# A change to a kernel

A Trainium2 kernel in raw Bass. Each change is traced through the code before it is run; then its result is given, and at the end why.

## The inputs

From the reference program:

~~~python
D_MODEL = 1024
BATCH = 1
SEQ = 256
DEPTH = 2
CHUNK = 64
HEAD_DIM = 64
ATTN_WIDTH = D_MODEL // 2
RWKV_WIDTH = D_MODEL - ATTN_WIDTH
N_Q_HEADS = ATTN_WIDTH // HEAD_DIM
N_KV_HEADS = 2
GQA_GROUP = N_Q_HEADS // N_KV_HEADS
KV_WIDTH = N_KV_HEADS * HEAD_DIM
WINDOW = 128
WINDOW_CHUNKS = WINDOW // CHUNK
N_RWKV_HEADS = RWKV_WIDTH // HEAD_DIM
DECAY_LORA = max(32, int(round(1.8 * D_MODEL ** 0.5 / 32)) * 32)
AAA_LORA = max(32, int(round(1.8 * D_MODEL ** 0.5 / 32)) * 32)
GATE_LORA = max(32, int(round(0.6 * D_MODEL ** 0.8 / 32)) * 32)
RWKV_LNX_EPS = 64e-5
PEER_HEADS = 8
PEER_TOPK = 16
N_SUBKEYS = 128
N_EXPERTS = N_SUBKEYS * N_SUBKEYS
PEER_HALF = 128
PEER_TOKEN_BLOCK = 128
PLE_DIM = 256
NORM_EPS = 1e-6
NEG_INF = -1e30
OFF_Q = 0
OFF_K = OFF_Q + ATTN_WIDTH
OFF_V = OFF_K + KV_WIDTH
OFF_RWKV = OFF_V + KV_WIDTH
RWKV_IN = 3 * RWKV_WIDTH + DECAY_LORA + AAA_LORA + GATE_LORA
IN_WIDTH = OFF_RWKV + RWKV_IN
kernel_name = "hybrid_swa_rwkv7_peer_block"
~~~

The reference program's inputs, by name, type and shape:

~~~text
x: float32 [1, 256, 1024]
p: float32 [2, 1, 256, 256]
norm_mix: float32 [2, 1024]
w_in: float32 [2, 1024, 2592]
b_in: float32 [2, 2592]
attn_sinks: float32 [2, 8]
attn_out_norm: float32 [2, 512]
rwkv_mu: float32 [2, 1824]
rwkv_w0: float32 [2, 512]
rwkv_w_up: float32 [2, 64, 512]
rwkv_a0: float32 [2, 512]
rwkv_a_up: float32 [2, 64, 512]
rwkv_g_up: float32 [2, 160, 512]
rwkv_k_k: float32 [2, 512]
rwkv_k_a: float32 [2, 512]
rwkv_r_k: float32 [2, 8, 64]
rwkv_lnx_w: float32 [2, 512]
rwkv_lnx_b: float32 [2, 512]
w_out: float32 [2, 1024, 1024]
norm_ffn: float32 [2, 1024]
peer_wq: float32 [2, 1024, 2048]
peer_keys: float32 [2, 2, 128, 128]
peer_u: float32 [2, 16384, 1024]
peer_v: float32 [2, 16384, 1024]
norm_ple: float32 [2, 1024]
ple_proj: float32 [2, 256, 1024]
ple_gate: float32 [2, 1024, 1024]
norm_final: float32 [1024]
~~~

## The kernel

This version passes the check below. Parts that the changes do not touch are left out, as marked.

~~~python
from contextlib import ExitStack
import numpy as np
import concourse.bass as bass
from concourse import mybir
F32 = mybir.dt.float32
F32R = mybir.dt.float32r
U32 = mybir.dt.uint32
ALU = mybir.AluOpType
ACT = mybir.ActivationFunctionType
AX = mybir.AxisListType
P = 128
DEPTH, SEQ, D = 2, 256, 1024
TB = SEQ // P
KT = D // P
CHUNK, HD, NH, NKV = 64, 64, 8, 2
NCHUNK = SEQ // CHUNK
EPS, LNX_EPS = 1e-6, 64e-5
EXP_MINUS_HALF = float(np.exp(-0.5))
SLOPES = [float(2.0 ** (-8.0 * (h + 1) / NH)) for h in range(NH)]
RW_TILES, IN_TILES = 15, 21
T_LORA, T_GATE, T_Q, T_K, T_V = 12, 13, 15, 19, 20
PH, TOPK, NSUB = 8, 16, 128
HC = 2 * PH
SLOTS = PH * TOPK
NQ = 4
QT = NSUB // NQ
HELD = 2 * QT
GROUP = 8
NGROUPS = SEQ // GROUP
A_FIRST, A_SECOND, A_TOP = 24, 40, 48
RING, SLABW = 4, 2048
S_IN, S_LORA, S_OUT, S_WQ, S_PEER, S_GATE, S_PLE, S_ALL = 0, 11, 12, 16, 24, 152, 156, 160
S_UV, S_VV = S_PEER + HELD // 2, S_PEER + HELD // 2 + HELD
U_ALL, V_ALL, U_PRE, V_PRE = 156, 155, 23, 22
C_GMIX, C_GFFN, C_GPLE, C_BIN, C_MU = 0, 8, 16, 24, 45
C_W0, C_A0, C_KK, C_KA, C_RK, C_LNW, C_LNB, C_AN, C_SINK, C_KEYS = 60, 64, 68, 72, 76, 80, 84, 88, 92, 100
NVEC = C_KEYS + 2 * NSUB
K_ID, K_ONES, K_PMASK, K_LMASK, K_RESET, K_DIST0, K_DIST1, K_IOTA, K_IOTA16 = 0, 128, 256, 512, 1280, 1536, 1664, 1920, 2048
NCONST = 2064
LEVELS = 6
def fills(layer, n):
    per_layer = S_ALL // RING - (1 if n % RING else 0)
    return layer * per_layer + n // RING + 1
class Tile:
    def __init__(self, layer, slab, part, count):
        self.layer, self.slab, self.part, self.count = layer, slab, part, count
def projection_tile(layer, stage, k):
    slab, u, v = {"in": (S_IN, 0, 0), "out": (S_OUT, 11, 10), "wq": (S_WQ, 15, 14), "ple": (S_GATE, U_PRE + NSUB, V_PRE + NSUB)}[stage]
    return Tile(layer, slab + k // 2, k % 2, layer * (V_ALL if k % 2 else U_ALL) + (v if k % 2 else u) + k // 2)
def hybrid_encoder(nc, x, w_slabs, peer_slabs, vecs, consts, p_t, g_final, out):
    with ExitStack() as ctx:
        def sem(name):
            return ctx.enter_context(nc.semaphore(name))
        first = (nc.sbuf_base + 31) // 32 * 8
        def place(name, at, shape, dt=F32):
            return nc.alloc_sbuf_tensor_at(name, [P] + shape, dt, offset=4 * (first + at))
        xres = place("xres", 0, [TB, D])
        hTh = place("hTh", 2048, [KT, SEQ], F32R)
        hTl = place("hTl", 4096, [KT, SEQ], F32R)
        ring = place("ring", 6144, [RING, SLABW])
        cst = place("cst", 14336, [NCONST])
        vec = place("vec", 16400, [DEPTH, NVEC])
# ... lines 63 to 65 left out
        M = 19424
        UH = place("UH", M, [2, D], F32R)
        UL = place("UL", M + 2048, [2, D], F32R)
        VH = place("VH", M + 4096, [2, D], F32R)
        VL = place("VL", M + 6144, [2, D], F32R)
        R = M + 8192
# ... lines 72 to 91 left out
        X = place("X", M + 4096, [TB * NH, P])
        XT = place("XT", M + 6144, [TB * NH, P])
        PX = place("PX", M + 8192, [TB * NH, P])
# ... lines 95 to 115 left out
        ST = place("ST", R + 20480, [2, 4, P])
# ... lines 117 to 120 left out
        GA = place("GA", R, [HELD, SEQ])
        WH = place("WH", R + 16384, [2, SEQ], F32R)
        WL = place("WL", R + 16896, [2, SEQ], F32R)
# ... lines 124 to 141 left out
        PS = ctx.enter_context(nc.psum_tensor("PS", [P, 8, 512], F32))
# ... lines 143 to 155 left out
        part_hi, part_lo, part_used = ((sem("u" + n), sem("v" + n)) for n in ("_hi", "_lo", "_used"))
# ... lines 157 to 177 left out
        hot2_made, hots_made, spread_ps, gated = (sem(n) for n in ("hot2_made", "hots_made", "spread_ps", "gated"))
        ga_ready, w_hi, w_lo, peer_ps = (sem(n) for n in ("ga_ready", "w_hi", "w_lo", "peer_ps"))
        sgm_ready, ple_sum = (sem(n) for n in ("sgm_ready", "ple_sum"))
        out_ready, out_done = sem("out_ready"), sem("out_done")
        dve_step, act_step, pool_step = sem("dve_step"), sem("act_step"), sem("pool_step")
        block = ctx.enter_context(nc.Block())
        def raw(slab, part):
            return ring[:, slab % RING, part * D:(part + 1) * D]
        high, low = (UH, VH), (UL, VL)
        u0 = [U_ALL * L + U_PRE for L in range(DEPTH)]
        v0 = [V_ALL * L + V_PRE for L in range(DEPTH)]
        @block.sync
        def _(sp):
            sp.dma_start(xres[:], x).then_inc(in_x, 16)
            sp.dma_start(cst[:], consts).then_inc(in_c, 16)
            sp.dma_start(vec[:], vecs).then_inc(in_v, 16)
            def load(layer, n, src):
                sp.dma_start(ring[:, n % RING, :], src).then_inc(filled[n % RING], 16)
            def wait_split(part, count):
                sp.wait_ge(part_lo[part], count)
            def wait_free(L, n):
                before, Lb = (n - RING, L) if n >= RING else (S_GATE + n if n else S_PLE, L - 1)
                if Lb < 0:
                    return
                if before == S_LORA:
                    sp.wait_ge(lora_ps, 3 * (Lb + 1))
                elif before == S_LORA - 1:
                    wait_split(0, projection_tile(Lb, "in", IN_TILES - 1).count + 1)
                elif before < S_PEER:
                    stage, k = ("in", before) if before < S_LORA else ("out", before - S_OUT) if before < S_WQ else ("wq", before - S_WQ)
                    wait_split(1, projection_tile(Lb, stage, 2 * k + 1).count + 1)
                elif before >= S_GATE:
                    wait_split(1, projection_tile(Lb, "ple", 2 * (before - S_GATE) + 1).count + 1)
                else:
                    wait_split(1, v0[L] + NSUB - 2 * (S_GATE - 1 - before))
            for L in range(DEPTH):
                for n in range(S_PEER + RING):
                    wait_free(L, n)
                    load(L, n, w_slabs[L, n] if n < S_PEER else peer_slabs[L, n - S_PEER])
                    if L == 0 and n == RING - 1:
                        sp.dma_start(praw[:], p_t).then_inc(in_p, 16)
                with sp.Fori(0, (S_UV - S_PEER) // RING) as i:
                    for j in range(RING):
                        wait_split(0, u0[L] + 2 * (RING * i + j) + 2)
                        load(L, j, peer_slabs[L, RING * i + (j + RING)])
                with sp.Fori(0, (S_VV - S_UV) // RING) as i:
                    for j in range(RING):
                        wait_split(1, v0[L] + RING * i + (j + 1))
                        load(L, j, peer_slabs[L, RING * i + (j + S_UV - S_PEER + RING)])
                with sp.Fori(0, (S_GATE - S_VV) // RING - 1) as i:
                    for j in range(RING):
                        wait_split(1, v0[L] + HELD + 2 * (RING * i + j) + 2)
                        load(L, j, peer_slabs[L, RING * i + (j + S_VV - S_PEER + RING)])
                for n in range(S_GATE, S_PLE + 1):
                    wait_free(L, n)
                    load(L, n, w_slabs[L, S_PEER + n - S_GATE])
            sp.wait_ge(ple_sum, DEPTH)
            sp.dma_start(gfin[:], g_final).then_inc(in_g, 16)
            sp.wait_ge(out_ready, TB)
            sp.dma_start(out, obuf[:]).then_inc(out_done, 16)
            sp.wait_ge(out_done, 16)
        @block.gpsimd
        def _(pool):
            pool.memset(zeros[:], 0.0).then_inc(zeros_made, 1)
            pool.wait_ge(in_c, 16)
            for L in range(DEPTH):
                for lv in range(LEVELS):
                    pool.wait_ge(prod_ready, 16 * (L + 1))
                    if lv >= 2:
                        pool.wait_ge(m_ps, 4 * LEVELS * L + 4 * (lv - 1))
                        pool.wait_ge(xm_ready, 4 * LEVELS * L + 4 * (lv - 1))
                    mask = cst[:, K_LMASK + lv * P:K_LMASK + (lv + 1) * P].unsqueeze(1).broadcast_to([P, 16, P])
                    pool.tensor_tensor(Mt[:, lv % 2], prods[:, :, 0:P], mask, ALU.mult).then_inc(mt_ready, 1)
        @block.scalar
        def _(act):
            steps = [0]
            def link(ins):
                steps[0] += 1
                ins.then_inc(act_step, 1)
                act.wait_ge(act_step, steps[0])
            def split(tile):
                if tile.count >= 2:
                    act.wait_ge(part_used[tile.part], tile.count - 1)
                act.wait_ge(filled[tile.slab % RING], 16 * fills(tile.layer, tile.slab))
                act.copy(high[tile.part][:, tile.count % 2], raw(tile.slab, tile.part)).then_inc(part_hi[tile.part], 1)
            def norm(r, xs_ready, gain):
                act.wait_ge(x_ready, xs_ready) if xs_ready else act.wait_ge(in_x, 16)
                for tb in range(TB):
                    act.activation(xn[:, tb], xres[:, tb], ACT.Square, accum_out=ssq[:, tb:tb + 1]).then_inc(sumsq, 1)
                act.wait_ge(mean_sq, r + 1)
                act.activation(rstd, ssq, ACT.Sqrt).then_inc(rms, 1)
                if gain is None:
                    return
                for k in range(KT):
                    act.wait_ge(xT_ps, 4 * r + k // 2 + 1)
                    act.activation(hTh[:, k], PS[:, k // 2, (k % 2) * SEQ:(k % 2 + 1) * SEQ], ACT.Identity, scale=gain[:, k:k + 1]).then_inc(hT_hi, 1)
            act.wait_ge(in_v, 16)
            for L in range(DEPTH):
                V = vec[:, L]
# ... lines 277 to 374 left out
                for n in range(8):
                    act.wait_ge(psc_ps, 8 * L + n + 1)
                    act.copy(sc[:, n // 4, 4 * (n % 4):4 * (n % 4) + 4], PS[:, n].rearrange("p (a b) -> p a b", a=4)).then_inc(psc_ready, 1)
                def split_tile(part, count, parity, place, half, fill):
                    act.wait_ge(part_used[part], count - 1)
                    act.wait_ge(filled[place], fill)
                    act.copy(high[part][:, parity], ring[:, place, half * D:(half + 1) * D]).then_inc(part_hi[part], 1)
                def gelu(place, j):
                    act.activation(GA[:, bass.ds(place, 1)], PS[:, 6 + j % 2:7 + j % 2, 0:SEQ], ACT.Gelu).then_inc(ga_ready, 1)
                def split_u(e0_8, j):
                    place = j // 2 % RING
                    split_tile(0, u0[L] + j + e0_8, (u0[L] + j) % 2, place, j % 2, 16 * fills(L, S_PEER + j // 2) + (16 // 8) * e0_8)
                def split_w(s, j):
                    act.wait_ge(part_used[1], v0[L] - 1 + s)
                    act.copy(WH[:, j % 2:j % 2 + 1], GA[:, bass.ds(s, 1)]).then_inc(w_hi, 1)
                split_u(0, 0)
                split_u(0, 1)
                for lo, hi in ((0, A_FIRST // 8), (A_FIRST // 8, A_SECOND // 8)):
                    with act.Fori(lo, hi) as i:
                        for j in range(8):
                            split_u(8 * i, j + 2)
                            gelu(8 * i + j, j)
                    tb = 0 if lo == 0 else 1
                    act.wait_ge(bd_ready, TB * L + tb + 1)
                    act.activation(slot[:, 2, tb], slot[:, 2, tb], ACT.Exp).then_inc(bexp_ready, 1)
                for e in range(A_SECOND, A_TOP):
                    split_u((e + 2) // 8 * 8, (e + 2) % 8)
                    gelu(e, e)
                act.wait_ge(slot_ps, L + 1)
                act.copy(sT[:, 0:2, 0:SEQ], PS[:, 4].rearrange("p (a b) -> p a b", a=2))
                act.copy(sT[:, 0:2, SEQ:], PS[:, 4].rearrange("p (a b) -> p a b", a=2)[:, :, 0:GROUP])
                act.copy(sT[:, 2, 0:SEQ], PS[:, 5, 0:SEQ])
                act.copy(sT[:, 2, SEQ:], PS[:, 5, 0:GROUP]).then_inc(slot_T, 1)
                with act.Fori(A_TOP // 8, HELD // 8 - 1) as i:
                    for j in range(8):
                        split_u(8 * i, j + 2)
                        gelu(8 * i + j, j)
                for j in range(6):
                    split_u(HELD - 8, j + 2)
                    gelu(HELD - 8 + j, j)
                def split_uv(i, j, part):
                    base = (u0[L] + HELD if part == 0 else v0[L]) + j
                    split_tile(part, RING * i + base, base % 2, j % RING, part, 16 * fills(L, S_UV + j) + 16 * i)
                def split_vv(i, j):
                    base = v0[L] + HELD + j
                    split_tile(1, 8 * i + base, base % 2, j // 2 % RING, j % 2, 16 * fills(L, S_VV + j // 2) + 16 * i)
                for j in range(2):
                    split_uv(0, j, 0)
                    gelu(HELD - 2 + j, j)
                split_uv(0, 0, 1)
                act.wait_ge(gated, NGROUPS * (NQ * L + 1))
                split_w(0, 0)
                def split_w_late(place, j):
                    act.wait_ge(part_used[1], v0[L] + HELD - 1 + place)
                    act.copy(WH[:, j % 2:j % 2 + 1], GA[:, bass.ds(place, 1)]).then_inc(w_hi, 1)
                def step(i, j):
                    s = RING * i + j
                    split_uv(i, j + 1, 1)
                    split_uv(i, j + 2, 0)
                    act.wait_ge(w_lo, NSUB * L + 1 + s)
                    gelu(s, j)
                    act.wait_ge(gated, NGROUPS * NQ * L + NGROUPS + 1 + s)
                    split_w(s + 1, j + 1)
                with act.Fori(0, HELD // RING - 1) as i:
                    for j in range(RING):
                        step(i, j)
                for s in range(HELD - RING, HELD):
                    if s < HELD - 1:
                        split_uv(s // RING, s % RING + 1, 1)
                    else:
                        split_vv(0, 0)
                    if s < HELD - 2:
                        split_uv(s // RING, s % RING + 2, 0)
                    else:
                        act.wait_ge(part_used[0], u0[L] + HELD + s + 1)
                    act.wait_ge(w_lo, NSUB * L + 1 + s)
                    gelu(s, s)
                    act.wait_ge(gated, NGROUPS * NQ * L + NGROUPS + 1 + s)
                    if s < HELD - 1:
                        split_w(s + 1, s + 1)
                    else:
                        split_w_late(0, 0)
                for lo, hi in ((0, QT // 8), (QT // 8, HELD // 8 - 1)):
                    with act.Fori(lo, hi) as i:
                        for j in range(8):
                            split_vv(i, j + 1)
                            if lo == 0:
                                act.wait_ge(gated, NGROUPS * (NQ * L + 3) + 1 + 8 * i + j)
                            split_w_late(8 * i + (j + 1), j + 1)
                for j in range(7):
# ... lines 465 to 477 left out
        def _(dve):
            steps = [0]
            def link(ins):
                steps[0] += 1
                ins.then_inc(dve_step, 1)
                dve.wait_ge(dve_step, steps[0])
            def mean_square(r):
                dve.wait_ge(sumsq, TB * (r + 1))
                dve.tensor_scalar(ssq, ssq, 1.0 / D, EPS, ALU.mult, ALU.add).then_inc(mean_sq, 1)
                dve.wait_ge(rms, r + 1)
                link(dve.reciprocal(rstd, rstd))
            def split(tile):
                dve.wait_ge(part_hi[tile.part], tile.count + 1)
                dve.tensor_tensor(low[tile.part][:, tile.count % 2], raw(tile.slab, tile.part),
                                  high[tile.part][:, tile.count % 2].bitcast(F32), ALU.subtract).then_inc(part_lo[tile.part], 1)
            def norm(r, gain):
                mean_square(r)
                for tb in range(TB):
                    dve.tensor_scalar(xn[:, tb], xres[:, tb], rstd[:, tb:tb + 1], None, ALU.mult).then_inc(xn_ready, 1)
                for k in range(KT):
                    dve.wait_ge(hT_hi, KT * r + k // 2 * 2 + 2)
                    dve.scalar_tensor_tensor(hTl[:, k], PS[:, k // 2, (k % 2) * SEQ:(k % 2 + 1) * SEQ], gain[:, k:k + 1],
                                             hTh[:, k].bitcast(F32), ALU.mult, ALU.subtract).then_inc(hT_lo, 1)
            def bc(col, n):
                return col.unsqueeze(2).broadcast_to([P, col.shape[1], n])
# ... lines 503 to 505 left out
            for L in range(DEPTH):
                V = vec[:, L]
# ... lines 508 to 510 left out
                if L == 0:
                    dve.wait_ge(p_hi, 1)
                    dve.tensor_tensor(pTl[:], praw[:], pTh[:].bitcast(F32), ALU.subtract).then_inc(p_lo, 1)
                dve.tensor_scalar(bq8, V[:, C_BIN + T_Q:C_BIN + T_K], HD ** -0.5, None, ALU.mult).then_inc(bq_ready, 1)
                dve.memset(fpad[:, :, 0:1], 0.0).then_inc(dve_step, 1)
                steps[0] += 1
                dve.wait_ge(dve_step, steps[0])
                for m in range(RW_TILES):
                    split(projection_tile(L, "in", m + 4))
                    dve.wait_ge(in_evac, IN_TILES * L + m + 1)
                    link(dve.tensor_tensor(fm[:, m], fpad[:, m, 0:SEQ], fpad[:, m, 1:SEQ + 1], ALU.subtract))
                    ins = dve.scalar_tensor_tensor(fm[:, m], fm[:, m], V[:, C_MU + m:C_MU + m + 1], fpad[:, m, 1:SEQ + 1], ALU.mult, ALU.add)
                ins.then_inc(mixed, 1)
# ... lines 524 to 526 left out
                for tb in range(TB):
# ... lines 528 to 539 left out
                    dve.tensor_scalar(anm[:, c], amax[:, c], -1.0, None, ALU.mult)
                    dve.tensor_tensor(asink[:, c], sinks, amax[:, c], ALU.subtract).then_inc(nm_ready, 1)
                for tb in range(TB):
                    c = slice(tb * NH, (tb + 1) * NH)
# ... lines 544 to 570 left out
                dve.wait_ge(csum_ready, 2 * L + 1)
                dve.tensor_tensor(cprev[:], csum[:], sw[:], ALU.subtract).then_inc(csum_ready, 1)
                dve.wait_ge(kss_ps, L + 1)
                dve.tensor_scalar(rnorm[:], PS[:, 6:8].rearrange("p a (b c) -> p (a b) c", b=2), 1e-24, None, ALU.max).then_inc(kss_max, 1)
# ... lines 575 to 661 left out
                dve.wait_ge(yTr_hi, L + 1)
                dve.tensor_tensor(hTl[:, 4:8], ytmp[:], hTh[:, 4:8].bitcast(F32), ALU.subtract).then_inc(yTr_ready, 1)
                for k in range(4, KT):
                    split(projection_tile(L, "out", k))
                dve.wait_ge(part_used[1], projection_tile(L, "out", KT - 1).count + 1)
                for n in range(4):
                    s = slice((n % 2) * 512, (n % 2 + 1) * 512)
                    ins = dve.tensor_tensor(xres[:, n // 2, s], xres[:, n // 2, s], PS[:, n], ALU.add)
                ins.then_inc(x_ready, 1)
                dve.wait_ge(x_ready, 3 * L + 1)
                for k in range(4):
                    split(projection_tile(L, "wq", k))
                norm(3 * L + 1, V[:, C_GFFN:C_GFFN + KT])
                for k in range(4, HC):
                    split(projection_tile(L, "wq", k))
                tiles = [0]
                def split_tile(part, count, parity, place, half):
                    dve.wait_ge(part_hi[part], count + 1)
                    dve.tensor_tensor(low[part][:, parity], ring[:, place, half * D:(half + 1) * D],
                                      high[part][:, parity].bitcast(F32), ALU.subtract).then_inc(part_lo[part], 1)
                def split_u(e, j):
                    split_tile(0, u0[L] + e, (u0[L] + j) % 2, j // 2 % RING, j % 2)
                def next_u(n=1):
                    for _ in range(n):
                        split_u(tiles[0], tiles[0] % 8)
                        tiles[0] += 1
                next_u(2)
                def top16(rows, n, values, vals, idx, scratch=None):
                    for r in range(rows):
                        ins = dve.max(vals[:, r, 0:8], values(r))
                    link(ins)
                    for r in range(rows):
                        dve.max_index(idx[:, r, 0:8], vals[:, r, 0:8], values(r))
                        ins = dve.match_replace(values(r), vals[:, r, 0:8], values(r), -3.0e38)
                        if r % 4 == 3:
                            next_u()
                    link(ins)
                    for r in range(rows):
                        ins = dve.max(vals[:, r, 8:16], values(r))
                    link(ins)
                    for r in range(rows):
                        ins = dve.max_index(idx[:, r, 8:16], vals[:, r, 8:16], values(r))
                    link(ins)
                for tb in range(TB):
                    dve.wait_ge(psc_ready, 8 * L + 4 * (tb + 1))
                    top16(HC, NSUB, lambda r: sc[:, tb, r], topv, topi)
                    link(dve.tensor_copy(topf[:], topi[:]))
                    tv = topv[:].rearrange("p (h c) k -> p h c k", c=2)
# ... lines 710 to 712 left out
                                           tv[:, :, 1].unsqueeze(2).broadcast_to([P, PH, TOPK, TOPK]), ALU.add))
                    top16(PH, TOPK * TOPK, lambda r: cand[:, r], bestv, bestc)
                    bflat = bestc[:].rearrange("p a b -> p (a b)")
                    dve.tensor_scalar(bestd[:, 0], bflat, 4, None, ALU.logical_shift_right)
                    link(dve.tensor_scalar(bestd[:, 1], bflat, 15, None, ALU.bitwise_and))
                    link(dve.tensor_copy(bestf[:].rearrange("p c a b -> p c (a b)"), bestd[:]))
                    for c in range(2):
                        link(dve.tensor_tensor(onehot[:], bestf[:, c].unsqueeze(3).broadcast_to([P, PH, TOPK, TOPK]),
                                               iota16.unsqueeze(1).unsqueeze(1).broadcast_to([P, PH, TOPK, TOPK]), ALU.is_equal))
                        link(dve.tensor_tensor(picked[:], onehot[:], tf[:, :, c].unsqueeze(2).broadcast_to([P, PH, TOPK, TOPK]), ALU.mult))
                        link(dve.tensor_reduce(slot[:, c, tb].rearrange("p (a b) -> p a b", a=PH), picked[:], AX.X, ALU.add))
                    s3 = slot[:, 2, tb].rearrange("p (a b) -> p a b", a=PH)
                    next_u((A_SECOND if tb else A_FIRST) - tiles[0])
                    dve.tensor_tensor(s3, bestv[:], bestv[:, :, 0:1].broadcast_to([P, PH, TOPK]), ALU.subtract).then_inc(bd_ready, 1)
                    next_u(2)
                    dve.wait_ge(bexp_ready, TB * L + tb + 1)
                    link(dve.tensor_reduce(gsum, s3, AX.X, ALU.add))
                    link(dve.reciprocal(gsum, gsum))
                    dve.tensor_tensor(s3, s3, bc(gsum, TOPK), ALU.mult).then_inc(slot_ready, 1)
                next_u(A_TOP + 2 - tiles[0])
                dve.wait_ge(slot_T, L + 1)
                g0 = NGROUPS * NQ * L
                def one_hots(g, group, b, chunk, wait=True):
                    if wait:
                        dve.wait_ge(spread_ps, g0 - 1 + g)
                    def column(c, n):
                        return sT[:, c, bass.ds(GROUP * group, GROUP)].unsqueeze(2).broadcast_to([P, GROUP, n])
                    dve.tensor_tensor(hot2[:, b], iota[:, QT * chunk:QT * (chunk + 1)].unsqueeze(1).broadcast_to([P, GROUP, QT]),
                                      column(1, QT), ALU.is_equal).then_inc(hot2_made, 1)
                    dve.tensor_tensor(hot1[:, b], iota.unsqueeze(1).broadcast_to([P, GROUP, NSUB]), column(0, NSUB), ALU.is_equal)
                    dve.wait_ge(hot2_made, g0 + 1 + g)
                    dve.tensor_tensor(hot2[:, b], hot2[:, b], column(2, QT), ALU.mult).then_inc(hots_made, 1)
                def apply_gates(g, group, b, chunk):
                    dve.wait_ge(spread_ps, g0 + 1 + g)
                    acts = GA[:, chunk % 2 * QT:chunk % 2 * QT + QT, bass.ds(GROUP * group, GROUP)]
                    dve.tensor_tensor(acts, acts, PS[:, 4 + b, 0:GROUP * QT].rearrange("p (t i) -> p i t", t=GROUP), ALU.mult).then_inc(gated, 1)
                def split_w(s, place, j):
                    dve.wait_ge(w_hi, NSUB * L + 1 + s)
                    dve.tensor_tensor(WL[:, j % 2:j % 2 + 1], GA[:, bass.ds(place, 1)], WH[:, j % 2:j % 2 + 1].bitcast(F32), ALU.subtract).then_inc(w_lo, 1)
                def split_uv(s, j, part):
                    base = u0[L] + HELD if part == 0 else v0[L]
                    split_tile(part, base + s, (base + j) % 2, j % RING, part)
                def split_vv(n, j):
                    split_tile(1, v0[L] + HELD + n, (v0[L] + j) % 2, j // 2 % RING, j % 2)
                one_hots(0, 0, 0, 0, bool(L))
                def first_chunk(r, j):
                    one_hots(2 * r + 1, 2 * r + 1, 1, 0)
                    apply_gates(2 * r, 2 * r, 0, 0)
                    if isinstance(r, int) and r >= HELD - A_TOP - 2:
                        split_uv(r - (HELD - A_TOP - 2), r % 2, 0)
                    else:
                        split_u(A_TOP + 2 + r, (j + 2) % 8)
                    one_hots(2 * r + 2, 2 * r + 2, 0, 1 if isinstance(r, int) and r == HELD - A_TOP - 1 else 0)
                    apply_gates(2 * r + 1, 2 * r + 1, 1, 0)
                dve.wait_ge(ga_ready, NSUB * L + QT)
                with dve.Fori(0, (HELD - A_TOP) // 8 - 1) as i:
                    for j in range(8):
                        first_chunk(8 * i + j, j)
                for j in range(8):
                    first_chunk(HELD - A_TOP - 8 + j, j)
                split_uv(0, 0, 1)
                split_w(0, 0, 0)
                def step(s, j, group, chunk, last=False):
                    split_uv(s + 1, j + 1, 1)
                    one_hots(s + (NGROUPS + 1), group + 1, (j + 1) % 2, chunk + last)
                    apply_gates(s + NGROUPS, group, j % 2, chunk)
                    if not isinstance(s, int) or s < HELD - 2:
                        split_uv(s + 2, j + 2, 0)
                    split_w(s + 1, s + 1, j + 1)
                for chunk in (1, 2):
                    s0 = QT * (chunk - 1)
                    dve.wait_ge(ga_ready, NSUB * L + QT * (chunk + 1))
                    with dve.Fori(0, QT // RING - 1) as i:
                        for j in range(RING):
                            step(RING * i + (j + s0), j, RING * i + j, chunk)
                    if chunk == 1:
                        for j in range(QT - RING, QT):
                            step(j, j, j, 1, j == QT - 1)
                for s in range(HELD - RING, HELD):
                    if s < HELD - 1:
                        step(s, s % RING, s % QT, 2)
                    else:
                        split_vv(0, 0)
                        one_hots(s + NGROUPS + 1, s % QT + 1, 0, 3)
                        apply_gates(s + NGROUPS, s % QT, 1, 2)
                        split_w(s + 1, 0, 0)
                dve.wait_ge(ga_ready, NSUB * (L + 1))
                def last_chunk(n, j, last=False):
                    split_vv(n + 1, j + 1)
                    if not last:
                        one_hots(n + (HELD + NGROUPS + 1), n + 1, (j + 1) % 2, 3)
                    apply_gates(n + (HELD + NGROUPS), n, j % 2, 3)
                    split_w(n + (HELD + 1), n + 1, j + 1)
                with dve.Fori(0, QT // 8 - 1) as i:
                    for j in range(8):
                        last_chunk(8 * i + j, j)
                for j in range(8):
                    last_chunk(QT - 8 + j, j, j == 7)
                with dve.Fori(QT // 8, HELD // 8 - 1) as i:
                    for j in range(8):
                        split_vv(8 * i + (j + 1), j + 1)
                        split_w(8 * i + (j + HELD + 1), 8 * i + (j + 1), j + 1)
                for j in range(7):
                    split_vv(HELD - 8 + j + 1, j + 1)
                    split_w(NSUB - 8 + j + 1, HELD - 8 + j + 1, j + 1)
                for k in range(4):
                    split(projection_tile(L, "ple", k))
# ... lines 820 to 842 left out
        def _(pe):
            mm = pe.matmul
            def norm(r):
                pe.wait_ge(xn_ready, TB * (r + 1))
                for k in range(KT):
                    for tb in range(TB):
                        ins = pe.transpose(PS[:, k // 2, (k % 2) * SEQ + tb * P:(k % 2) * SEQ + (tb + 1) * P], xn[:, tb, k * P:(k + 1) * P], ident)
                    if k % 2:
                        ins.then_inc(xT_ps, 1)
                pe.wait_ge(hT_lo, KT * (r + 1))
            def channel_rows(tile, dst):
                pe.wait_ge(part_lo[tile.part], tile.count + 1)
                b, n = tile.count % 2, 0
                for k in range(KT):
                    ks = slice(k * P, (k + 1) * P)
                    for w, h in ((high, hTh), (high, hTl), (low, hTh)):
                        ins = mm(dst, w[tile.part][:, b, ks], h[:, k], start=n == 0, stop=n == 3 * KT - 1)
                        n += 1
                ins.then_inc(part_used[tile.part], 1)
            def token_rows(L, stage, k0, hi, lo, ktiles, bank0):
                for k in range(ktiles):
                    tile = projection_tile(L, stage, k0 + k)
                    pe.wait_ge(part_lo[tile.part], tile.count + 1)
                    b = tile.count % 2
                    for tb in range(TB):
                        for c, (h, w) in enumerate(((hi, high), (hi, low), (lo, high))):
                            for s in range(2):
                                ins = mm(PS[:, bank0 + 2 * tb + s], h[:, k, tb * P:(tb + 1) * P], w[tile.part][:, b, s * 512:(s + 1) * 512],
                                         start=k == 0 and c == 0, stop=k == ktiles - 1 and c == 2)
                    ins.then_inc(part_used[tile.part], 1)
            pe.wait_ge(in_c, 16)
            pe.wait_ge(zeros_made, 1)
            for L in range(DEPTH):
                V = vec[:, L]
# ... lines 877 to 980 left out
                for c in range(NCHUNK):
# ... lines 982 to 997 left out
                    if c < NCHUNK - 1:
                        for h in range(NH):
                            hr = slice(64 * (h % 2), 64 * (h % 2) + 64)
                            dst = PS[hr, 3, (h // 2) * HD:(h // 2 + 1) * HD]
                            mm(dst, btok[rows, tb, h * HD:(h + 1) * HD], sa[rows, h * HD:(h + 1) * HD], start=True, stop=False)
                            ins = mm(dst, ktok[rows, tb, h * HD:(h + 1) * HD], vtok[rows, tb, h * HD:(h + 1) * HD], start=False, stop=True)
                        ins.then_inc(st_ps, 1)
                    if c:
                        pe.wait_ge(y_ready, NCHUNK * L + c)
                    for t in range(4):
                        if c:
                            mm(PS[rows, 2, t * P:(t + 1) * P], ar[:, t, tb, 1, cols], ST[:, (c - 1) % 2, t], start=True, stop=False)
                        for h in (2 * t, 2 * t + 1):
                            dst = PS[rows, 2, h * HD:(h + 1) * HD]
                            mm(dst, prods[:, tb * NH + h, 128 + o:128 + o + 64], sa[:, h * HD:(h + 1) * HD], start=c == 0, stop=False)
                            ins = mm(dst, prods[:, tb * NH + h, 384 + o:384 + o + 64], vtok[:, tb, h * HD:(h + 1) * HD], start=False, stop=c == 0 or h % 2 == 1)
                    ins.then_inc(y_ps, 1)
                pe.wait_ge(yn_ready, L + 1)
# ... lines 1016 to 1027 left out
                for n in range(8):
                    for j in range(4):
                        hc = 4 * (n % 4) + j
                        keys = V[:, C_KEYS + (hc % 2) * NSUB:C_KEYS + (hc % 2 + 1) * NSUB]
                        ins = mm(PS[:, n, j * P:(j + 1) * P], qT[:, hc, (n // 4) * P:(n // 4 + 1) * P], keys, start=True, stop=True)
                    ins.then_inc(psc_ps, 1)
                pe.wait_ge(psc_ready, 8 * (L + 1))
                for n in range(4):
                    mm(PS[:, n], zeros[:], cst[:, 0:512], start=True, stop=False, skip_group_check=True)
                g0 = NGROUPS * NQ * L
                def hidden(e, j):
                    pe.wait_ge(part_lo[0], u0[L] + 1 + e)
                    if L or not isinstance(e, int) or e > 1:
                        pe.wait_ge(ga_ready, NSUB * L - 1 + e)
                    b, n = (u0[L] + j) % 2, 0
                    for k in range(KT):
                        ks = slice(k * P, (k + 1) * P)
                        for u, h in ((UH, hTh), (UH, hTl), (UL, hTh)):
                            ins = mm(PS[:, 6 + j % 2, 0:SEQ], u[:, b, ks], h[:, k], start=n == 0, stop=n == 3 * KT - 1)
                            n += 1
                    ins.then_inc(part_used[0], 1)
                def spread(g, b):
                    pe.wait_ge(hots_made, g0 + 1 + g)
                    if L or not isinstance(g, int) or g:
                        pe.wait_ge(gated, g0 - 1 + g)
                    for t in range(GROUP):
                        ins = mm(PS[:, 4 + b, t * QT:(t + 1) * QT], hot1[:, b, t], hot2[:, b, t], start=True, stop=True)
                    ins.then_inc(spread_ps, 1)
                def spend(e, j):
                    pe.wait_ge(part_lo[1], v0[L] + 1 + e)
                    pe.wait_ge(w_lo, NSUB * L + 1 + e)
                    b = (v0[L] + j) % 2
                    for tb in range(TB):
                        for w, v in ((WH, VH), (WH, VL), (WL, VH)):
                            for s in range(2):
                                ins = mm(PS[:, 2 * tb + s], w[:, j % 2, tb * P:(tb + 1) * P], v[:, b, s * 512:(s + 1) * 512],
                                         start=False, stop=False, skip_group_check=True)
                    ins.then_inc(part_used[1], 1)
                for e in range(4):
                    hidden(e, e)
                with pe.Fori(1, A_TOP // 4) as i:
                    for j in range(4):
                        hidden(4 * i + j, j)
                pe.wait_ge(slot_ready, TB * (L + 1))
                for c in range(3):
                    for tb in range(TB):
                        at = (c % 2) * SEQ + tb * P
                        ins = pe.transpose(PS[:, 4 + c // 2, at:at + P], slot[:, c, tb], ident)
                ins.then_inc(slot_ps, 1)
                for r in range(2):
                    hidden(A_TOP + r, r)
                    spread(2 * r, 0)
                    spread(2 * r + 1, 1)
                with pe.Fori(1, (HELD - A_TOP) // 2) as i:
                    for j in range(2):
                        hidden(2 * i + (j + A_TOP), j)
                        spread(4 * i + 2 * j, 0)
                        spread(4 * i + (2 * j + 1), 1)
                with pe.Fori(0, HELD // 4) as i:
                    for j in range(4):
                        spread(4 * i + (j + NGROUPS), j % 2)
                        hidden(4 * i + (j + HELD), j)
                        spend(4 * i + j, j)
                with pe.Fori(HELD // 4, (HELD + QT) // 4) as i:
                    for j in range(4):
                        spread(4 * i + (j + NGROUPS), j % 2)
                        spend(4 * i + j, j)
                with pe.Fori((HELD + QT) // 4, NSUB // 4) as i:
                    for j in range(4):
                        spend(4 * i + j, j)
                for n in range(4):
                    ins = mm(PS[:, n], zeros[:], cst[:, 0:512], start=False, stop=True, skip_group_check=True)
                ins.then_inc(peer_ps, 1)
                norm(3 * L + 2)
# ... lines 1102 to 1105 left out
def shape_constants():
# ... lines 1107 to 1118 left out
    for k0, q0, nk in ((K_DIST0, 0, P), (K_DIST1, P, 2 * P)):
        q, key = q0 + i[:, None], np.arange(nk)[None, :]
        back = q // CHUNK - key // CHUNK
        c[:, k0:k0 + nk] = np.where((back >= 0) & (back <= 1), np.abs(q - key), 1e33)
    c[:, K_IOTA:K_IOTA + NSUB] = i[None, :]
    c[:, K_IOTA16:K_IOTA16 + TOPK] = np.arange(TOPK)[None, :]
    return c
def lay_out(a):
    f = np.float32
    A, RW = 768, 1824
    w_in, b_in = np.asarray(a["w_in"]), np.asarray(a["b_in"])
    q_order = np.concatenate([np.concatenate([np.arange(HD) + HD * t, np.arange(HD) + HD * (t + 4)]) for t in range(4)])
    def in_tiles(m):
        pad = np.zeros(m.shape[:-1] + (RW_TILES * P - RW,), f)
        return np.concatenate([m[..., A:A + RW], pad, m[..., q_order], m[..., 512:A]], -1)
    def column_slabs(w):
        n = w.shape[1] // P
        s = w.reshape(KT, P, n, P).transpose(2, 1, 0, 3).reshape(n, P, D)
        if n % 2:
            s = np.concatenate([s, np.zeros((1, P, D), f)])
        return s.reshape(-1, 2, P, D).transpose(0, 2, 1, 3).reshape(-1, P, SLABW)
    def row_slabs(w):
        return w.reshape(-1, 2, P, D).transpose(0, 2, 1, 3).reshape(-1, P, SLABW)
    def cols(v):
        return v.reshape(-1, P).T
    slabs, vecs, peer = [], [], []
    for L in range(DEPTH):
# ... lines 1146 to 1156 left out
        vecs.append(np.concatenate(v, 1))
        u = g("peer_u").reshape(NSUB, NSUB, KT, P).transpose(1, 3, 2, 0).reshape(NSUB, P, D)
        t = g("peer_v").reshape(NSUB, NSUB, D).transpose(1, 0, 2)
        pairs = lambda m: m.reshape(-1, 2, P, D).transpose(0, 2, 1, 3).reshape(-1, P, SLABW)
        peer.append(np.concatenate([pairs(u[:HELD]), np.concatenate([u[HELD:], t[:HELD]], 2), pairs(t[HELD:])]))
# ... lines 1162 to 1171 left out
def kernel(**inputs):
# ... lines 1173 to 1176 left out
    for name, v in lay_out(inputs).items():
        v = np.ascontiguousarray(v)
        arrays[f"in_{name}"] = v
        args.append(nc.dram_tensor(f"in_{name}", v.shape, mybir.dt.from_np(v.dtype), kind="ExternalInput").ap())
    out = nc.dram_tensor("out", (P, TB, D), F32, kind="ExternalOutput").ap()
# ... lines 1182 to 1185 left out
~~~

## The check

Each version is built for the chip and then run in the instruction-level simulator with its race detector on. The run must end, and the outputs must be finite and agree with the reference within bounds. A version can fail by a data race, a semaphore race, a deadlock, NaN or inf, wrong values, a read of memory that it has not written, or a refusal by the build. The simulator fills memory that was never written with NaN and refuses most reads of bytes that still belong to an earlier tile.

## Change 1, to the kernel above

~~~diff
--- before.py
+++ after.py
@@ -27,7 +27,7 @@
 HELD = 2 * QT
 GROUP = 8
 NGROUPS = SEQ // GROUP
-A_FIRST, A_SECOND, A_TOP = 24, 40, 48
+A_FIRST, A_SECOND, A_TOP = 16, 28, 32
 RING, SLABW = 4, 2048
 S_IN, S_LORA, S_OUT, S_WQ, S_PEER, S_GATE, S_PLE, S_ALL = 0, 11, 12, 16, 24, 152, 156, 160
 S_UV, S_VV = S_PEER + HELD // 2, S_PEER + HELD // 2 + HELD
@@ -248,6 +248,16 @@
                         pool.wait_ge(xm_ready, 4 * LEVELS * L + 4 * (lv - 1))
                     mask = cst[:, K_LMASK + lv * P:K_LMASK + (lv + 1) * P].unsqueeze(1).broadcast_to([P, 16, P])
                     pool.tensor_tensor(Mt[:, lv % 2], prods[:, :, 0:P], mask, ALU.mult).then_inc(mt_ready, 1)
+                def split_u(e, half, place, j):
+                    pool.wait_ge(part_hi[0], u0[L] + 1 + e)
+                    b = (u0[L] + j) % 2
+                    pool.tensor_tensor(UL[:, b], ring[:, place, half * D:(half + 1) * D], UH[:, b].bitcast(F32), ALU.subtract).then_inc(part_lo[0], 1)
+                with pool.Fori(0, HELD // 8) as i:
+                    for j in range(8):
+                        split_u(8 * i + j, j % 2, j // 2 % RING, j)
+                with pool.Fori(0, (NSUB - HELD) // RING) as i:
+                    for j in range(RING):
+                        split_u(RING * i + (j + HELD), 0, j, j)
         @block.scalar
         def _(act):
             steps = [0]
@@ -389,15 +399,21 @@
                     act.copy(WH[:, j % 2:j % 2 + 1], GA[:, bass.ds(s, 1)]).then_inc(w_hi, 1)
                 split_u(0, 0)
                 split_u(0, 1)
-                for lo, hi in ((0, A_FIRST // 8), (A_FIRST // 8, A_SECOND // 8)):
-                    with act.Fori(lo, hi) as i:
-                        for j in range(8):
-                            split_u(8 * i, j + 2)
-                            gelu(8 * i + j, j)
-                    tb = 0 if lo == 0 else 1
+                def exponentials(tb):
                     act.wait_ge(bd_ready, TB * L + tb + 1)
                     act.activation(slot[:, 2, tb], slot[:, 2, tb], ACT.Exp).then_inc(bexp_ready, 1)
-                for e in range(A_SECOND, A_TOP):
+                with act.Fori(0, A_FIRST // 8) as i:
+                    for j in range(8):
+                        split_u(8 * i, j + 2)
+                        gelu(8 * i + j, j)
+                exponentials(0)
+                with act.Fori(A_FIRST // 8, A_SECOND // 8) as i:
+                    for j in range(8):
+                        split_u(8 * i, j + 2)
+                        gelu(8 * i + j, j)
+                for e in range(A_SECOND // 8 * 8, A_TOP):
+                    if e == A_SECOND:
+                        exponentials(1)
                     split_u((e + 2) // 8 * 8, (e + 2) % 8)
                     gelu(e, e)
                 act.wait_ge(slot_ps, L + 1)
@@ -429,9 +445,9 @@
                     act.copy(WH[:, j % 2:j % 2 + 1], GA[:, bass.ds(place, 1)]).then_inc(w_hi, 1)
                 def step(i, j):
                     s = RING * i + j
+                    act.wait_ge(w_lo, NSUB * L + 1 + s)
                     split_uv(i, j + 1, 1)
                     split_uv(i, j + 2, 0)
-                    act.wait_ge(w_lo, NSUB * L + 1 + s)
                     gelu(s, j)
                     act.wait_ge(gated, NGROUPS * NQ * L + NGROUPS + 1 + s)
                     split_w(s + 1, j + 1)
@@ -674,18 +690,10 @@
                 norm(3 * L + 1, V[:, C_GFFN:C_GFFN + KT])
                 for k in range(4, HC):
                     split(projection_tile(L, "wq", k))
-                tiles = [0]
                 def split_tile(part, count, parity, place, half):
                     dve.wait_ge(part_hi[part], count + 1)
                     dve.tensor_tensor(low[part][:, parity], ring[:, place, half * D:(half + 1) * D],
                                       high[part][:, parity].bitcast(F32), ALU.subtract).then_inc(part_lo[part], 1)
-                def split_u(e, j):
-                    split_tile(0, u0[L] + e, (u0[L] + j) % 2, j // 2 % RING, j % 2)
-                def next_u(n=1):
-                    for _ in range(n):
-                        split_u(tiles[0], tiles[0] % 8)
-                        tiles[0] += 1
-                next_u(2)
                 def top16(rows, n, values, vals, idx, scratch=None):
                     for r in range(rows):
                         ins = dve.max(vals[:, r, 0:8], values(r))
@@ -693,8 +701,6 @@
                     for r in range(rows):
                         dve.max_index(idx[:, r, 0:8], vals[:, r, 0:8], values(r))
                         ins = dve.match_replace(values(r), vals[:, r, 0:8], values(r), -3.0e38)
-                        if r % 4 == 3:
-                            next_u()
                     link(ins)
                     for r in range(rows):
                         ins = dve.max(vals[:, r, 8:16], values(r))
@@ -722,14 +728,11 @@
                         link(dve.tensor_tensor(picked[:], onehot[:], tf[:, :, c].unsqueeze(2).broadcast_to([P, PH, TOPK, TOPK]), ALU.mult))
                         link(dve.tensor_reduce(slot[:, c, tb].rearrange("p (a b) -> p a b", a=PH), picked[:], AX.X, ALU.add))
                     s3 = slot[:, 2, tb].rearrange("p (a b) -> p a b", a=PH)
-                    next_u((A_SECOND if tb else A_FIRST) - tiles[0])
                     dve.tensor_tensor(s3, bestv[:], bestv[:, :, 0:1].broadcast_to([P, PH, TOPK]), ALU.subtract).then_inc(bd_ready, 1)
-                    next_u(2)
                     dve.wait_ge(bexp_ready, TB * L + tb + 1)
                     link(dve.tensor_reduce(gsum, s3, AX.X, ALU.add))
                     link(dve.reciprocal(gsum, gsum))
                     dve.tensor_tensor(s3, s3, bc(gsum, TOPK), ALU.mult).then_inc(slot_ready, 1)
-                next_u(A_TOP + 2 - tiles[0])
                 dve.wait_ge(slot_T, L + 1)
                 g0 = NGROUPS * NQ * L
                 def one_hots(g, group, b, chunk, wait=True):
@@ -749,35 +752,26 @@
                 def split_w(s, place, j):
                     dve.wait_ge(w_hi, NSUB * L + 1 + s)
                     dve.tensor_tensor(WL[:, j % 2:j % 2 + 1], GA[:, bass.ds(place, 1)], WH[:, j % 2:j % 2 + 1].bitcast(F32), ALU.subtract).then_inc(w_lo, 1)
-                def split_uv(s, j, part):
-                    base = u0[L] + HELD if part == 0 else v0[L]
-                    split_tile(part, base + s, (base + j) % 2, j % RING, part)
+                def split_v(s, j):
+                    split_tile(1, v0[L] + s, (v0[L] + j) % 2, j % RING, 1)
                 def split_vv(n, j):
                     split_tile(1, v0[L] + HELD + n, (v0[L] + j) % 2, j // 2 % RING, j % 2)
                 one_hots(0, 0, 0, 0, bool(L))
-                def first_chunk(r, j):
-                    one_hots(2 * r + 1, 2 * r + 1, 1, 0)
-                    apply_gates(2 * r, 2 * r, 0, 0)
-                    if isinstance(r, int) and r >= HELD - A_TOP - 2:
-                        split_uv(r - (HELD - A_TOP - 2), r % 2, 0)
-                    else:
-                        split_u(A_TOP + 2 + r, (j + 2) % 8)
-                    one_hots(2 * r + 2, 2 * r + 2, 0, 1 if isinstance(r, int) and r == HELD - A_TOP - 1 else 0)
-                    apply_gates(2 * r + 1, 2 * r + 1, 1, 0)
                 dve.wait_ge(ga_ready, NSUB * L + QT)
-                with dve.Fori(0, (HELD - A_TOP) // 8 - 1) as i:
-                    for j in range(8):
-                        first_chunk(8 * i + j, j)
-                for j in range(8):
-                    first_chunk(HELD - A_TOP - 8 + j, j)
-                split_uv(0, 0, 1)
+                def first_chunk(g, b, last=False):
+                    one_hots(g + 1, g + 1, (b + 1) % 2, int(last))
+                    apply_gates(g, g, b, 0)
+                with dve.Fori(0, NGROUPS // 2 - 1) as i:
+                    for b in range(2):
+                        first_chunk(2 * i + b, b)
+                for b in range(2):
+                    first_chunk(NGROUPS - 2 + b, b, b == 1)
+                split_v(0, 0)
                 split_w(0, 0, 0)
                 def step(s, j, group, chunk, last=False):
-                    split_uv(s + 1, j + 1, 1)
+                    split_v(s + 1, j + 1)
                     one_hots(s + (NGROUPS + 1), group + 1, (j + 1) % 2, chunk + last)
                     apply_gates(s + NGROUPS, group, j % 2, chunk)
-                    if not isinstance(s, int) or s < HELD - 2:
-                        split_uv(s + 2, j + 2, 0)
                     split_w(s + 1, s + 1, j + 1)
                 for chunk in (1, 2):
                     s0 = QT * (chunk - 1)
@@ -1076,13 +1070,11 @@
                 ins.then_inc(slot_ps, 1)
                 for r in range(2):
                     hidden(A_TOP + r, r)
-                    spread(2 * r, 0)
-                    spread(2 * r + 1, 1)
+                    spread(r, r)
                 with pe.Fori(1, (HELD - A_TOP) // 2) as i:
                     for j in range(2):
                         hidden(2 * i + (j + A_TOP), j)
-                        spread(4 * i + 2 * j, 0)
-                        spread(4 * i + (2 * j + 1), 1)
+                        spread(2 * i + j, j)
                 with pe.Fori(0, HELD // 4) as i:
                     for j in range(4):
                         spread(4 * i + (j + NGROUPS), j % 2)
~~~

### Trace

1. The hunks, in order.
   - Constants: `A_FIRST, A_SECOND, A_TOP` go from 24, 40, 48 to 16, 28, 32.
   - GpSimd: a new `split_u` reads `ring` and UH, writes UL and increments `part_lo[0]`, for 64 + 64 tiles per layer.
   - ScalarE: the exponentials are re-placed, and the `w_lo` wait in `step` moves ahead of the two `split_uv` calls.
   - VectorE: every U low split goes away (`next_u`, `split_u`, `split_uv(..., 0)`). `split_v` stays, and `first_chunk` now takes one group per call.
   - TensorE: one `spread` per `hidden` in the first chunk instead of two.

2. Constants and ScalarE loops. The first loop covers e = 0..15, then `exponentials(0)`. The second has `Fori(2, 3)`, e = 16..23. The static part runs e = 24..31 with `exponentials(1)` before e = 28. The next loop starts at `A_TOP // 8` = 4, so e = 32. Each trip splits e+2: at e = 31 `split_u(32, 1)` is tile 33, count u0+33, and it waits `part_used[0]` >= u0+32, so hidden(31) is done before gelu(31). No tile is skipped or repeated. `bd_ready` comes from VectorE's top-k work, which no longer splits any U tile itself; the `bexp_ready` wait between its two halves is met by `exponentials(0)`, earlier in ScalarE's queue, so there is no cycle here.

3. First-chunk spread counts. TensorE runs spread(0), spread(1), then `spread(2 * i + j, j)` for i = 1..15, giving 2..31. VectorE makes hots for g+1 with g = 0..31, ending with g = 32, chunk 1, group 32, which reads sT's padded columns. The later PE loop begins at spread(32), bank 4. The bank is g mod 2 throughout, and `hots_made` and `gated` advance one per group. `ga_ready` >= 32 is met by gelu(31), which precedes the `slot_ps` wait. Counts agree.

4. GpSimd operands. UL, ring and UH are all SBUF; no PSUM is touched. Tile size is [128, 1024], with u halves chosen by `j % 2` and place `j // 2 % RING` for two-U slabs, then half 0 and place j for mixed slabs. Slab S_UV + s lands in slot s % 4 (S_UV = 56). Indices match ScalarE's `split_u` and `split_uv`.

5. Question: can GpSimd's increment of `part_lo[0]` satisfy TensorE's wait for VectorE's last wq tile? U_PRE = 11 + 4 + 8 = 23, so the wq even tiles end at count u0-1. GpSimd needs `part_hi[0]` >= u0+1, from ScalarE's `split_u(0, 0)`. That follows eight waits on `psc_ps`, which TensorE reaches only after the query projection, hence after consuming tile u0-1. The handover at the front is ordered. At the back, ScalarE waits `part_used[0]` >= u0+128 at s = 63, before any ple split, so VectorE's next increment follows GpSimd's last. No semaphore race is found.

6. UL reuse. GpSimd writes parity b for tile e after ScalarE's high copy, which waited `part_used[0]` >= count-1, meaning tile e-2 was consumed. UH is overwritten by tile e+2 only after TensorE consumed e, which needed `part_lo[0]` for e. Both UH and UL are protected.

7. Ring reuse for two-U slabs. SP waits `wait_split(0, u0[L] + 2 * (RING * i + j) + 2)`, now GpSimd's own increments in queue order. At i = 0, j = 0 it needs u0+2, i.e. tiles 0 and 1 both split. This directly covers the new reader.

8. Ring reuse for mixed slabs. The SP lines, unchanged, are `wait_split(1, v0[L] + RING * i + (j + 1))` followed by `load(L, j, ...)`. They count only VectorE's V low split, while the slab's other half holds U tile HELD+s. Before, `split_uv(0, 0, 0)` preceded `split_uv(0, 0, 1)` on VectorE, and `split_uv(s + 2, j + 2, 0)` preceded the V split of s+2, so the V count implied the U half had been read. Now the U half is read by `pool.tensor_tensor(UL[:, b], ring[:, place, ...])` on another queue. Question: does anything else order GpSimd's read of U(64+s) before V(s)'s low split?

9. First trip, s = 0, L = 0. ScalarE copies U(64) high, gelu(62), U(65) high, gelu(63), V(0) high. U(65)'s wait is `part_used[0]` >= u0+64, so hidden(63) is done; that proves GpSimd finished U(63), not U(64). VectorE's `split_v(0, 0)` waits `part_hi[1]` >= v0+1. Its earlier gates wait on spread(31), which on TensorE comes before spread(32) and hidden(64). Hidden(64) is the first TensorE instruction to wait for U(64)'s low half. So `part_lo[1]` can reach v0+1 while GpSimd still has U(64) to read from slot 0, and SP then issues the DMA of slab S_UV+4 into all of slot 0.

10. Middle trip, V(s+1). ScalarE now waits `w_lo` >= 1+s, then V(s+1) waits `part_used[1]` >= v0+s, spend(s-1). On TensorE hidden(64+s-1) precedes spend(s-1), so GpSimd is known only through U(64+s-1). `w_lo` comes from VectorE's W split of s, which depends on gelu, gates and ScalarE, not on GpSimd's U(64+s+1). The moved wait adds delay but no edge to GpSimd. The U(64+s+1) read therefore has no ordered place before the refill of slot (s+1) % 4; the nearest proof is two tiles short.

11. Could another engine supply it? TensorE's `part_lo[0]` wait for that tile comes in hidden(64+s+1), later than everything SP needs. In the mixed-slab stretch VectorE's `ga_ready` waits cover only chunk starts (64 and 96). SP itself waits on nothing else here, and its last `part_lo[0]` wait reached u0+64. The `filled` semaphore orders readers after the load, not the load after readers. The Trainium skill's big-picture page says engines run in parallel and meet only through semaphores, so the read and the DMA write stay unordered.

12. Weighing. Indices, counts, handovers and UL reuse hold, and no cycle was found. The mixed-slab refill lost its protection: a GpSimd read of ring and a DMA write of the same slot have no semaphore between them, for s = 0 and on later trips. Typical timing may leave the data intact, but the missing order exists on any schedule. The forecast is a data race in the ring.

Verdict before the run: it fails with a data race (chance of passing: 7 in 100).

### Result

The version failed with a data race.

~~~text
RaceCondition: Single-core race (core 0)
WRITE(ring_52) without proper synchronization with prior op READ(ring_52) which is Pool instruction #77, but this WRITE is only synchronized with Pool instructions through #76. The current op is SDMA packets on HWDGE queue of SP (qSPDynamicHW) engines 0,1,2,3,4,5,6,7,8,9,10,11,12,13,14,15 (#64 on engine 0).
Prior Instruction I-721 :  PL TensorTensor wait:S[u_hi]>=R[Pool_tmp_718] out=[dt.float32r@UL_59_set+1024:[[2048, 128], [1, 1024]]] in=[dt.float32@ring_52_set:[[8192, 128], [1, 1024]], dt.float32@UH_58_set+1024:[[2048, 128], [1, 1024]]] op=AluOpType.subtract  update:S[u_lo]++1
Current Instruction I-270 :  SP DMACopy out=[dt.float32@ring_52_set:[[8192, 128], [1, 2048]], R64[SP_bcreg0_lo:SP_bcreg0_hi]] in=[dt.float32@in_peer_slabs_set:R[SP_tmp_268][[2048, 128], [1, 2048]], R64[SP_bcreg0_lo:SP_bcreg0_hi]] queue=qSPDynamicHW mode=Copy oob_is_err=True cce_op=AluOpType.bypass single_packet=False ant_dge_precooked=True  update:S[filled0]+=16
~~~

## Trying a fix

Steps 8 to 11 found this. The Pool READ of ring_52, `I-721`, is the U low split that updates `u_lo`; the SP WRITE, `I-270`, is the refill. SP must also wait on `part_lo[0]` for U tile HELD+s, directly before that load, where no compute engine is delayed.

~~~diff
--- before.py
+++ after.py
@@ -223,4 +223,5 @@
                 with sp.Fori(0, (S_VV - S_UV) // RING) as i:
                     for j in range(RING):
+                        wait_split(0, u0[L] + HELD + RING * i + (j + 1))
                         wait_split(1, v0[L] + RING * i + (j + 1))
                         load(L, j, peer_slabs[L, RING * i + (j + S_UV - S_PEER + RING)])
~~~

GpSimd raises `part_lo[0]` to u0+HELD+s+1 exactly when U tile HELD+s is split, so both low splits of the mixed slab now precede its refill. The largest count, u0+128, is reached without slab s+4, so no cycle appears. VectorE's later increments follow GpSimd's last. The two-U and two-V refills already count their own readers. What remains is a fault in left-out lines or one that this race hid. Chance of passing: 88 in 100.

The patched version passed the check.

The run confirms that the added wait removes the reported race and that no other fault appears under the check; the patched version was not run on a chip. The patch cures the fault and keeps GpSimd's splits. SP's refill gives up only its freedom to run ahead of the U read. "no compute engine is delayed" is too strong: ScalarE waits on `filled`, so a later load can hold it. By the same count, a wait on `part_lo[0]` in VectorE's `split_v`, before the V split, should also serve (not run).

## Why change 1 failed

The rule comes from the code and the Trainium skill's big-picture page: engines meet only through semaphores, so a refill has to be ordered after each read of the slot. Before the change, VectorE split both halves in order, U first, and V's count therefore covered both. On a chip the DMA could replace U's bytes before the read (not run).

The trace in hindsight. Step 8 decided it, by noting that the mixed-slab wait counts only V while the U half had gained a reader on another queue. Steps 9, 10 and 11 hold as well. Step 5's front handover leans on the query projection, whose TensorE lines are left out; the patched version keeps that handover and passed.

To carry over. When a read of one half of a shared DMA buffer moves to another engine, check that the refill's wait still follows that read; a count kept by the other half's reader covers it only if the moved read is ordered before that reader's increment, by the order of one engine, as before this change, or by a wait.
